# A change to a kernel

A Trainium2 kernel in raw Bass. Each change is traced through the code before it is run; then its result is given, and at the end why.

## The inputs

From the reference program:

~~~python
D_MODEL = 1024
BATCH = 1
SEQ = 256
DEPTH = 2
HEAD_DIM = 64
ROPE_THETA = 10000.0
NORM_EPS = 1e-6
Q_BLOCK = 128
NEG_INF = -1e30
NSA_Q_HEADS = 8
NSA_KV_HEADS = 2
NSA_GROUP = NSA_Q_HEADS // NSA_KV_HEADS
N_BRANCH = 3
CMP_LEN = 32
CMP_STRIDE = 16
CMP_HIDDEN = 256
SLC_LEN = 64
SLC_TOPN = 16
WIN_LEN = 512
FORCE_BONUS = 1e4
DIL_PAIRS = ((128, 1), (512, 4), (2048, 16))
DIL_N_GROUPS = len(DIL_PAIRS)
DIL_HEADS_PER_GROUP = 4
DIL_SLOT_HEADS = DIL_N_GROUPS * DIL_HEADS_PER_GROUP
DIL_MAX_WINDOW = max(w for w, _ in DIL_PAIRS)
SB_HEADS = D_MODEL // HEAD_DIM
D_FF = 2816
CONV_WIDTH = 3
NSA_Q_COLS = NSA_Q_HEADS * HEAD_DIM
NSA_KV_COLS = 2 * N_BRANCH * NSA_KV_HEADS * HEAD_DIM
NSA_GATE_COLS = NSA_Q_HEADS * N_BRANCH
DIL_COLS = 3 * DIL_SLOT_HEADS * HEAD_DIM
EVEN_IN = NSA_Q_COLS + NSA_KV_COLS + NSA_GATE_COLS + DIL_COLS
EVEN_OUT = NSA_Q_HEADS * HEAD_DIM + DIL_HEADS_PER_GROUP * HEAD_DIM
ODD_IN = 3 * SB_HEADS * HEAD_DIM
ODD_OUT = SB_HEADS * HEAD_DIM
def setup_inputs(seed: int = 0) -> dict:
    key = jax.random.key(seed)
    ks = jax.random.split(key, 13)
    n_even = (DEPTH + 1) // 2
    n_odd = DEPTH // 2
    f32 = jnp.float32
    def w(k, shape, fan_in):
        return jax.random.normal(k, shape, f32) * fan_in ** -0.5
    return {
        'x': jax.random.normal(ks[0], (BATCH, SEQ, D_MODEL), f32),
        'norm_g': 1.0 + 0.05 * jax.random.normal(ks[1], (DEPTH, 4, D_MODEL), f32),
        'even_w_in': w(ks[2], (n_even, D_MODEL, EVEN_IN), D_MODEL),
        'even_w_out': w(ks[3], (n_even, EVEN_OUT, D_MODEL), EVEN_OUT),
        'cmp_pe': 0.02 * jax.random.normal(ks[4], (n_even, 2, CMP_LEN, HEAD_DIM), f32),
        'cmp_w1': w(ks[5], (n_even, 2, CMP_LEN * HEAD_DIM, CMP_HIDDEN), CMP_LEN * HEAD_DIM),
        'cmp_w2': w(ks[6], (n_even, 2, CMP_HIDDEN, HEAD_DIM), CMP_HIDDEN),
        'odd_w_in': w(ks[7], (n_odd, D_MODEL, ODD_IN), D_MODEL),
        'odd_w_out': w(ks[8], (n_odd, ODD_OUT, D_MODEL), ODD_OUT),
        'ffn_w_up': w(ks[9], (DEPTH, D_MODEL, 2 * D_FF), D_MODEL),
        'ffn_conv_w': w(ks[10], (DEPTH, CONV_WIDTH, 2 * D_FF), CONV_WIDTH),
        'ffn_conv_b': 0.02 * jax.random.normal(ks[11], (DEPTH, 2 * D_FF), f32),
        'ffn_w_down': w(ks[12], (DEPTH, D_FF, D_MODEL), D_FF),
    }
def setup_inputs(seed=0):
    import zlib
    import numpy as np
    out = dict(_drawn_inputs(seed))
    spreads = {}
    factors = {}
    for name, (base, spread) in spreads.items():
        noise = np.random.default_rng([zlib.crc32(name.encode()), seed]).standard_normal(out[name].shape)
        drawn = base * np.exp(spread * noise) if base else spread * noise
        out[name] = jnp.asarray(drawn.astype(out[name].dtype))
    for name, factor in factors.items():
        out[name] = (out[name] * factor).astype(out[name].dtype)
    return out
~~~

## The kernel

This version passes the check below. Parts that the changes do not touch are left out, as marked.

~~~python
from contextlib import ExitStack
import numpy as np
import concourse.bass as bass
from concourse import mybir
F32 = mybir.dt.float32
F32R = mybir.dt.float32r
BF16 = mybir.dt.bfloat16
U32 = mybir.dt.uint32
ALU = mybir.AluOpType
ACT = mybir.ActivationFunctionType
AX = mybir.AxisListType
P = 128
SEQ = 256
TT = SEQ // P
D = 1024
KT = D // P
HD = 64
EPS = 1e-6
NEG = -1e30
NSA_HEADS = 8
NSA_G = 2
NSA_PER = NSA_HEADS // NSA_G
# ... lines 23 to 29 left out
CMP_H = 256
# ... lines 31 to 34 left out
SLOTS = 4
# ... lines 36 to 38 left out
SB_HEADS = 16
SCALE = HD ** -0.5
BLK = 512
UNIT = 4 * BLK
RING = 4
LOOK = 2
UP_CHUNKS = 2 * FT * P // BLK
EVEN_KT = (NSA_HEADS + SLOTS) * HD // P
STAGES = [("in0", 7 * 2 + 4), ("out0", 2 * EVEN_KT // 4), ("up0", UP_CHUNKS * 2), ("down0", 2 * FT // 4),
          ("in1", 6 * 2), ("out1", 2 * KT // 4), ("up1", UP_CHUNKS * 2), ("down1", 2 * FT // 4)]
FIRST_UNIT = {}
# ... lines 50 to 56 left out
def build(nc, x, weights, wgate, cmpw2, pe2, gpre, gpost, convw, rope, ropec, cmask, rows, masks, gcol, tri,
          out):
    ctx = ExitStack()
    with ctx:
        def sem(name):
            return ctx.enter_context(nc.semaphore(name))
# ... lines 63 to 65 left out
        xn = sb("xn", [P, TT, D])
        xpair = sb("xpair", [P, KT, 2, SEQ], F32R)
        xhi, xlo = xpair[:, :, 0, :], xpair[:, :, 1, :]
        raw = sb("raw", [P, RING, UNIT])
        whi = sb("whi", [P, RING, UNIT], F32R)
        wlo = sb("wlo", [P, RING, UNIT], F32R)
        def top(name, shape, dt=F32):
            return ctx.enter_context(nc.sbuf_tensor(name, shape, dt, side="right"))
        c_gpre = top("c_gpre", [P, D])
# ... lines 75 to 80 left out
        c_identf = top("c_identf", [P, P])
# ... lines 82 to 89 left out
        rstd = top("rstd", [P, 2, TT])
# ... lines 91 to 95 left out
        qkT = sb("qkT", [P, 18, SEQ], F32, a)
# ... lines 97 to 135 left out
        ps = ctx.enter_context(nc.psum_tensor("ps", [P, 8, BLK], F32))
        psq = ps[:, :, :].rearrange("p b (q c) -> p (b q) c", c=P)
        psh = ps[:, :, :].rearrange("p b (q c) -> p (b q) c", c=SEQ)
        HALVED = 2
        PIECES = [(0, 0, 1), (0, 1, 2), (0, 2, 4), (1, 0, 2), (1, 2, 4)]
        SPLIT_ONCE = sum(1 for _, _, b1 in PIECES if b1 < 4)
        def piece_of(i):
            u, b0, b1 = PIECES[i]
            return u, slice(b0 * BLK, b1 * BLK), b1 == 4
# ... lines 145 to 149 left out
        ROW_BANK = (4, 2, 3, 6)
        gcol_in, gpre_in, gpost_in, wg_in, tables_in, late_in = (
            sem(s + "_in") for s in ("gcol", "gpre", "gpost", "wg", "tables", "late"))
        x_in = [sem(f"x_in{t}") for t in range(TT)]
        out_done = sem("out_done")
        raw_in = [sem(f"raw_in{s}") for s in range(RING)]
        first_in = [sem(f"first_in{i}") for i in range(len(PIECES))]
        first_hi, first_lo = sem("first_hi"), sem("first_lo")
# ... lines 158 to 163 stand in the diff
            sem("pre_" + s) for s in ("sq", "ms", "rstd", "xn", "tr", "hi", "lo"))
        y_done = [sem(f"y_done{t}") for t in range(TT)]
        post_sq, post_ms, post_rstd, post_yg, post_h = (
            sem(s) for s in ("post_sq", "post_ms", "post_rstd", "post_yg", "post_h"))
        in_free_act = sem("in_free_act")
        rope_parts, staged, turned, turned_out = sem("rope_parts"), sem("staged"), sem("turned"), sem("turned_out")
        wg_pad, wg_done, gate_ready, gate_out, gate_turned, gate_tanh, gate_done = (
            sem(s) for s in ("wg_pad", "wg_done", "gate_ready", "gate_out", "gate_turned", "gate_tanh", "gate_done"))
        x2_turned, x2_out, xb_pad, xb_sum, xb_hid, xb_split = (
            sem(s) for s in ("x2_turned", "x2_out", "xb_pad", "xb_sum", "xb_hid", "xb_split"))
        hid_out, hid_turned, hid_gelu, hid_spread = (
            sem(s) for s in ("hid_out", "hid_turned", "hid_gelu", "hid_spread"))
        cmp_ready, kc_prod, kc_rot, vc_out, kc_turned, kc_out = (
            sem(s) for s in ("cmp_ready", "kc_prod", "kc_rot", "vc_out", "kc_turned", "kc_out"))
        cs_ready, cs_step, cs_exp, pc_turned, pc_out = (
            sem(s) for s in ("cs_ready", "cs_step", "cs_exp", "pc_turned", "pc_out"))
        vc_zero, kc_zero = sem("vc_zero"), sem("kc_zero")
# ... lines 181 to 187 stand in the diff
            sem("up_" + s) for s in ("tok", "staged", "turned", "copy", "sum", "ident", "tap1", "free", "gelu", "hf", "hi", "lo"))
        EVEN_STEPS = [("unit", 0, 0), ("unit", 0, 1), ("gate",), ("unit", 1, 0), ("gateT",), ("x2T",), ("unit", 1, 1),
                      ("unit", 2, 0), ("cmp1", 0, 0), ("unit", 2, 1), ("turn", 1), ("cmp1", 0, 1),
                      ("unit", 3, 0), ("cmp1", 1, 0), ("turn", 2), ("unit", 3, 1), ("cmp1", 1, 1),
                      ("unit", 4, 0), ("turn", 3), ("hidT",), ("unit", 4, 1), ("cmp2",), ("unit", 5, 0),
                      ("turn", 4), ("kcT",), ("unit", 5, 1), ("cscore",), ("unit", 6, 0), ("turn", 5),
                      ("unit", 6, 1)]
        ODD_STEPS = [("unit", c, half) for c in range(6) for half in range(2)]
        ODD_TILE = {1: 0, 2: SB_HEADS // 2, 3: 4, 4: SB_HEADS // 2 + 4}
        EVEN_ACT = 3
        EVEN_ROT = 5
        ITEMS = [("dil", 2 * pair + e, t) for pair in range(SLOTS // 2) for t in reversed(range(TT)) for e in range(2)] + \
# ... lines 200 to 215 left out
        def ends(steps, first):
            u, found = first, {}
            for step in steps:
                if step[0] in ("unit", "cmp1"):
                    u += 1
                    if step[2] == 1:
                        found[step[:2]] = u
            return found
        EVEN_END, ODD_END = ends(EVEN_STEPS, FIRST_UNIT["in0"]), ends(ODD_STEPS, FIRST_UNIT["in1"])
        TILE_MAJOR = [(c, t) for t in range(TT) for c in range(2)]
        HALF_MAJOR = [(c, t) for c in range(2) for t in range(TT)]
# ... lines 227 to 232 stand in the diff
            return 4 * ((par + 1 - layer) % 2)
        def uhalf(i):
            return slice(i * UNIT // 2, (i + 1) * UNIT // 2)
        def colhalf(c):
            return slice(c * BLK, (c + 1) * BLK)
# ... lines 238 to 245 left out
        def _(sp):
            sp.dma_start(h[:, 0, :], x[0:P, :]).then_inc(x_in[0], 16)
            for i in range(len(PIECES)):
                u, cols, done = piece_of(i)
                sp.dma_start(raw[:, u, cols], weights[u, :, cols]).then_inc(first_in[i], 16)
# ... lines 251 to 274 left out
        def _(act):
# ... lines 276 to 280 left out
            def split(slot, at, wait_used):
                act.wait_ge(raw_in[slot], 16 * (at[1] - (1 if slot < HALVED else 0)))
                if wait_used:
                    act.wait_ge(unit_used, at[0] - (RING - 1))
                act.copy(whi[:, slot, :], raw[:, slot, :]).then_inc(hi_done, 1)
            def split_half(u, i):
                slot = u % RING
                if i == 0:
                    act.wait_ge(raw_in[slot], 16 * (u // RING + 1 - (1 if slot < HALVED else 0)))
                    act.wait_ge(unit_used, u - (RING - 1))
                act.copy(whi[:, slot, uhalf(i)], raw[:, slot, uhalf(i)]).then_inc(hi_done if i else first_hi, 1)
# ... lines 292 to 295 left out
            def split_piece(i):
                u, cols, done = piece_of(i)
                act.wait_ge(first_in[i], 16)
                act.copy(whi[:, u, cols], raw[:, u, cols]).then_inc(hi_done if done else first_hi, 1)
            def row_squares(t, c):
                act.wait_ge(x_in[t], 16)
                act.activation(vbuf[:, t, colhalf(c)], h[:, t, colhalf(c)], ACT.Square, scale=D ** -0.5,
                               accum_out=meanh[:, 0, t, c:c + 1]).then_inc(pre_sq, 1)
            def row_block_hi(k):
# ... lines 305 to 307 left out
                act.activation(xhi[:, k, 0:P], ps[:, ROW_BANK[k], 0:P], ACT.Identity,
                               scale=c_gcol[:, k:k + 1]).then_inc(row_hi, 1)
            def row_half_hi(t, c):
                act.wait_ge(row_gain, 2 * t + c)
                act.copy(xhi[:, 4 * c:4 * c + 4, t * P:(t + 1) * P],
                         xn[:, t, colhalf(c)].rearrange("p (k c) -> p k c", c=P)).then_inc(row_hi, 1)
# ... lines 314 to 320 stand in the diff
                post_squares(p - 1, 1)
                pre_his(p, 0)
                squares(p, 1)
                pre_his(p, 1)
                if p < 3:
                    next_gpre(p)
                load_gain(c_gpost, gpost, p, gpost_in)
            def next_gpre(p):
                act.wait_ge(pre_xn, normed_until(p + 1, 0))
# ... lines 330 to 338 stand in the diff
                for c, t in order[:cut] if part == 0 else order[cut:]:
                    act.wait_ge(y_done[t], 2 * p + c + 1)
                    act.activation(xn[:, t, colhalf(c)], ps[:, y_bank(p, t, c), :], ACT.Square,
                                   scale=D ** -0.5, accum_out=meanh[:, 1, t, c:c + 1]).then_inc(post_sq, 1)
            def plain_stage(name, ahead=0):
                for u in range(FIRST_UNIT[name] + ahead, FIRST_UNIT[name] + dict(STAGES)[name]):
# ... lines 345 to 363 left out
            def values_out(v0, bank, c0, c1):
                for t in range(TT):
                    ins = act.activation(vbuf[:, t, v0:v0 + c1 - c0], ps[:, bank + t, c0:c1], ACT.Identity,
                                         scale=rstd[:, 0, t:t + 1])
                ins.then_inc(in_free_act, 1)
# ... lines 369 to 469 left out
            def ffn(layer):
# ... lines 471 to 473 left out
                u0, k0 = FIRST_UNIT[f"up{layer}"], layer * UP_CHUNKS
                def identities(par, at, cofs):
                    b0 = up_bank(layer, par)
# ... lines 477 to 482 left out
                    for bank in range(2):
                        if not first:
                            act.wait_ge(up_sum, 2 * (at - 1) + (2 * layer * (UP_CHUNKS - 1) + bank + 1))
                        for m in (2 * bank, 2 * bank + 1):
                            act.activation(conv[:, par, m, :], ps[:, b0 + m, 0:SEQ], ACT.Identity,
                                           scale=c_conv[:, bass.ds(cofs + (4 * m + 2), 1)],
# ... lines 489 to 503 left out
                with act.Fori(0, (UP_CHUNKS - 1) // 2) as i:
                    for j in range(2):
                        par = (1 + j) % 2
# ... lines 507 to 536 left out
            for step in ODD_STEPS:
                if step[0] == "unit":
                    split_ahead(u)
                    u += 1
                    if step == ("unit", 5, 0):
# ... lines 542 to 544 left out
                        for hd in range(2):
                            sb_log(0, hd)
                    if step[2] == 1:
                        c = step[1]
                        if c == 5:
                            for hd in range(2):
# ... lines 551 to 560 stand in the diff
                    if n + 2 < NP:
                        sb_exp(n + 2, hd)
                if n + 2 < NP:
                    for hd in range(2):
                        sb_log(n + 2, hd)
            plain_stage("out1")
# ... lines 567 to 570 left out
        def _(dve):
            def split(slot, at):
                dve.wait_ge(hi_done, at + 1)
                dve.tensor_tensor(wlo[:, slot, :], raw[:, slot, :], whi[:, slot, :].bitcast(F32),
                                  ALU.subtract).then_inc(lo_done, 1)
            def split_half(u, i):
                slot = u % RING
                before = SPLIT_ONCE + u - (FIRST_UNIT["out0"] + LOOK)
# ... lines 579 to 583 left out
                dve.tensor_tensor(wlo[:, slot, uhalf(i)], raw[:, slot, uhalf(i)], whi[:, slot, uhalf(i)].bitcast(F32),
                                  ALU.subtract).then_inc(lo_done if i else first_lo, 1)
            def split_ahead(u):
                v = u + LOOK
                if v < NUNITS:
                    split(v % RING, v)
            def pre_ms_of(p, t):
# ... lines 591 to 609 stand in the diff
                                  ALU.mult).then_inc(post_yg, 1)
            def post_ms_of(p, t):
                dve.wait_ge(post_sq, 4 * p + Y_ORDER[p].index((1, t)) + 1)
                dve.tensor_scalar(ms[:, 1, t:t + 1], meanh[:, 1, t, 0:1], meanh[:, 1, t, 1:2], EPS, ALU.add,
                                  ALU.add).then_inc(post_ms, 1)
            def post_residual(p, t):
                dve.wait_ge(post_yg, 2 * TT * p + (2 * t + 2 if Y_ORDER[p] is TILE_MAJOR else TT + t + 1))
                dve.wait_ge(post_rstd, TT * p + t + 1)
                for c in range(2):
                    dve.scalar_tensor_tensor(h[:, t, colhalf(c)], xn[:, t, colhalf(c)], rstd[:, 1, t:t + 1],
                                             h[:, t, colhalf(c)], ALU.mult, ALU.add).then_inc(post_h, 1)
            def junction(p):
                dve.wait_ge(gpost_in, 16 * (p + 1))
                post_gain(p, 0, 0)
                if Y_ORDER[p] is HALF_MAJOR:
                    post_gain(p, 0, 1)
                post_ms_of(p, 0)
# ... lines 627 to 632 stand in the diff
                    post_gain(p, 0, 1)
                post_ms_of(p, 1)
                post_gain(p, 1, 1)
                post_residual(p, 1)
                if p < 3:
# ... lines 638 to 641 left out
            def split_piece(i):
                u, cols, done = piece_of(i)
# ... lines 644 to 647 left out
                dve.tensor_tensor(wlo[:, u, cols], raw[:, u, cols], whi[:, u, cols].bitcast(F32),
                                  ALU.subtract).then_inc(lo_done if done else first_lo, 1)
            def row_block_lo(k):
# ... lines 651 to 654 left out
                dve.scalar_tensor_tensor(xlo[:, k, 0:P], ps[:, ROW_BANK[k], 0:P], c_gcol[:, k:k + 1],
                                         xhi[:, k, 0:P].bitcast(F32), ALU.mult, ALU.subtract).then_inc(row_lo, 1)
            def row_half_gain(t, c):
                dve.wait_ge(pre_tr, 2 * t + c + 1)
                dve.tensor_tensor(xn[:, t, colhalf(c)].rearrange("p (k c) -> p k c", c=P),
                                  ps[:, T_BANK[0] + 2 * t + c, :].rearrange("p (k c) -> p k c", c=P),
                                  c_gcol[:, 4 * c:4 * c + 4].unsqueeze(2).to_broadcast([P, 4, P]),
                                  ALU.mult).then_inc(row_gain, 1)
            def row_half_lo(t, c):
                dve.wait_ge(row_gain, 2 * t + c)
                dve.wait_ge(row_hi, ROW_K + 2 * t + c)
                tok = slice(t * P, (t + 1) * P)
                dve.tensor_tensor(xlo[:, 4 * c:4 * c + 4, tok], xn[:, t, colhalf(c)].rearrange("p (k c) -> p k c", c=P),
                                  xhi[:, 4 * c:4 * c + 4, tok].bitcast(F32), ALU.subtract).then_inc(row_lo, 1)
# ... lines 669 to 685 left out
            def rotate(c):
                bank = 2 * (c % 2)
# ... lines 688 to 691 left out
                for t in range(TT):
# ... lines 693 to 695 left out
                    half = HD // 2
# ... lines 697 to 885 left out
            def ffn(layer):
                u0, k0 = FIRST_UNIT[f"up{layer}"], layer * UP_CHUNKS
                def sums(par, at):
                    for bank in range(2):
                        b0 = up_bank(layer, par) + 2 * bank
# ... lines 891 to 894 left out
                def taps(par, at, cofs):
                    b0 = up_bank(layer, par)
# ... lines 897 to 930 left out
            def sb_softplus(n, hd):
                sp = sb_sp[:, n % 3, hd]
                dve.wait_ge(sb_ln, 2 * n + hd + 1)
                dve.scalar_tensor_tensor(sp, ps[:, sb_bank(n) + hd, 0:384], 0.0, sp, ALU.max,
                                         ALU.add).then_inc(sb_spd, 1)
            def sb_out(n):
                dve.wait_ge(sb_pv, n + 1)
                dve.tensor_copy(xhi[:, n, :], ps[:, 6 + n % 2, 0:SEQ]).then_inc(sb_ohi, 1)
                dve.wait_ge(sb_ohi, n + 1)
                dve.tensor_tensor(xlo[:, n, :], ps[:, 6 + n % 2, 0:SEQ], xhi[:, n, :].bitcast(F32),
                                  ALU.subtract).then_inc(sb_olo, 1)
            u = FIRST_UNIT["in1"]
            for step in ODD_STEPS:
                if step[0] == "unit":
                    split_ahead(u)
                    u += 1
                    if step == ("unit", 5, 0):
                        for hd in range(2):
                            sb_minus_abs(0, hd)
                        for hd in range(2):
                            sb_softplus(0, hd)
                        for hd in range(2):
# ... lines 953 to 962 stand in the diff
                for hd in range(2):
                    if 1 <= n and n + 1 < NP:
                        sb_softplus(n + 1, hd)
                    if n + 2 < NP:
                        sb_minus_abs(n + 2, hd)
# ... lines 968 to 973 left out
        def _(pool):
            pool.memset(c_mask[:, 0:2, :], 0.0).then_inc(warm_set, 1)
            pool.memset(mhalf[:], -0.5).then_inc(half_set, 1)
            pool.memset(c_identf[:], 0.0).then_inc(ident_zero, 1)
# ... lines 978 to 986 left out
            def power(p, which, t, ready, done):
                pool.wait_ge(ready, TT * p + t + 1)
                pool.tensor_tensor(rstd[:, which, t:t + 1], ms[:, which, t:t + 1], mhalf[:], ALU.pow).then_inc(done, 1)
# ... lines 990 to 992 left out
            pool.tensor_scalar(rstdh[:], rstd[:, 0, :], 0.5, None, ALU.mult).then_inc(half_rstd, 1)
            pool.wait_ge(tables_in, 16 * TABLES)
            for t in range(TT):
                pool.tensor_scalar(c_rope[:, :, :, t, :], c_rope[:, :, :, t, :], rstd[:, 0, t:t + 1], None,
                                   ALU.mult).then_inc(rope_set, 1)
# ... lines 998 to 1023 left out
            def ffn(layer):
                k0 = layer * UP_CHUNKS
                def hidden(par, at, tile):
                    pool.wait_ge(up_gelu, k0 + 1 + at)
                    pool.tensor_tensor(hidf[:, par], act_g[:, par], conv[:, par, 2:4, :], ALU.mult).then_inc(up_hf, 1)
                    pool.wait_ge(up_hi, k0 + 1 + at)
                    pool.tensor_tensor(hid_lo[:, tile, :], hidf[:, par], hid_hi[:, tile, :].bitcast(F32),
                                       ALU.subtract).then_inc(up_lo, 1)
# ... lines 1032 to 1040 left out
            pool.tensor_copy(tri_r, c_tri[:]).then_inc(tri_cast, 1)
            def sb_split(n, hd):
# ... lines 1043 to 1047 left out
                pool.tensor_tensor(sb_splo[:, n % 2, hd], sb_sp[:, n % 3, hd], sb_sphi[:, n % 2, hd].bitcast(F32),
                                   ALU.subtract).then_inc(sb_spl, 1)
            for n in range(NP):
                for hd in range(2):
                    sb_split(n, hd)
            junction(2)
            ffn(1)
        @block.tensor
        def _(pe):
            def pre(p, t):
# ... lines 1058 to 1064 stand in the diff
                pe.matmul(out, s_hi, m_lo, start=False, stop=False, skip_group_check=shared)
                return pe.matmul(out, s_lo, m_hi, start=False, stop=stop, skip_group_check=shared)
            def tile_block(slot, b, kt, ohi, olo, t, out, start, stop):
                cols, tok = slice(b * BLK, (b + 1) * BLK), slice(t * P, (t + 1) * P)
                return three(out, ohi[:, kt, tok], olo[:, kt, tok], whi[:, slot, cols], wlo[:, slot, cols], start, stop)
            def token_block(slot, b, kt, ohi, olo, banks, start, stop):
                for t in range(TT):
                    ins = tile_block(slot, b, kt, ohi, olo, t, ps[:, banks[t], :], start, stop)
                return ins
            def in_unit(u, bank, half):
                slot = u % RING
                pe.wait_ge(lo_done, u + 1)
                for b in range(4):
                    kt = 4 * half + b
                    ins = token_block(slot, b, kt, xhi, xlo, (bank, bank + 1), kt == 0, kt == KT - 1)
                ins.then_inc(unit_used, 1)
            def channel_blocks(slot, par, half):
                for m in range(4):
# ... lines 1083 to 1090 stand in the diff
                channel_blocks(u % RING, par, half)
            def first_units(u0, p, bank=0, tile_ready=None):
                def products(x, w, u, blocks, t):
                    for b in blocks:
                        kt = 4 * (u - u0) + b
                        ins = pe.matmul(ps[:, bank + t, :], x[:, kt, t * P:(t + 1) * P],
                                        w[:, u % RING, b * BLK:(b + 1) * BLK], start=kt == 0 and x is xhi and w is whi,
# ... lines 1098 to 1103 stand in the diff
                    pe.wait_ge(pre_lo, normed_until(p, t) + u - u0 + 1)
                    return products(xlo, whi, u, range(4), t)
                for t in range(TT):
                    for u in (u0, u0 + 1):
                        pe.wait_ge(lo_done, u + 1)
                        high(u, range(4), t)
                        products(xhi, wlo, u, range(4), t)
                    low(u0, t)
                    if t == 0:
                        pre(p, 1)
                    ins = low(u0 + 1, t)
                    if t == TT - 1:
                        ins.then_inc(unit_used, 2)
                    elif tile_ready is not None:
                        ins.then_inc(tile_ready, 1)
            def rows_turned(t):
                pe.wait_ge(x_in[t], 16)
                for c in range(2):
                    for k in range(4 * c, 4 * c + 4):
                        at = 4 * ROW_BANK[k] if 4 * t + c == 0 else 4 * T_BANK[0] + 8 * t + k
# ... lines 1124 to 1129 left out
            def row_units():
                def products(x, w, kts, t, start=False, stop=False):
                    for kt in kts:
                        u, b = kt // 4, kt % 4
                        ins = pe.matmul(ps[:, t, :], x[:, kt, t * P:(t + 1) * P], w[:, u, b * BLK:(b + 1) * BLK],
                                        start=start and kt == kts[0], stop=stop and kt == kts[-1])
                    return ins
                def kts_of(i):
                    u, b0, b1 = PIECES[i]
                    return range(4 * u + b0, 4 * u + b1)
                def high(i):
                    kts = kts_of(i)
# ... lines 1142 to 1171 left out
                products(xhi, whi, range(4, 8), 1)
                products(xhi, wlo, range(4, 8), 1)
                pe.wait_ge(row_lo, ROW_T1 + 1)
                products(xlo, whi, range(4, 8), 1, stop=True).then_inc(unit_used, 2)
            def out_blocks(name, p, kts, ohi, olo, first, last, ready=None, tiles=range(TT)):
                u0 = FIRST_UNIT[name]
                for blk in range(first, last):
                    c, kt, u, b = blk // kts, blk % kts, u0 + blk // 4, blk % 4
                    if b == 0 or blk == first:
                        pe.wait_ge(lo_done, u + 1)
                    if ready is not None and c == 0:
                        ready(kt, tiles)
                    for t in tiles:
# ... lines 1185 to 1191 stand in the diff
                        else:
                            ins.then_inc(unit_used, 1)
            def out_proj(name, p, kts, ohi, olo, first, ready=None):
                tail = 2 * kts - 8
                out_blocks(name, p, kts, ohi, olo, first, tail, ready)
                for t in range(TT):
                    out_blocks(name, p, kts, ohi, olo, max(first, tail), 2 * kts, ready, (t,))
# ... lines 1199 to 1203 left out
            def dil_qk(n):
                t = ITEMS[n][2]
                w, tok = P * (t + 1), slice(t * P, (t + 1) * P)
# ... lines 1207 to 1215 left out
                for e in range(2):
                    o = s_half(n + e)
                    pe.matmul(psh[:, o:o + 2, 0:w], c_identb[:], msk[:, 0:2, :], start=False, stop=True,
                              skip_group_check=True)
                    pe.matmul(psh[:, o + 2, 0:w], c_identb[:], msk[:, 2, :], start=False, stop=True,
                              skip_group_check=True).then_inc(it_scores, 1)
            def nsa_qk(n):
                _, j, t = ITEMS[n]
                o, w = s_half(n), P * (t + 1)
                tok = slice(t * P, (t + 1) * P)
# ... lines 1226 to 1232 left out
                for g in range(NSA_G):
                    ins = pe.matmul(psh[:, o + 2 * g:o + 2 * g + 2, w - P:w], c_identb[:],
                                    c_mask[:, 0:1, P:SEQ].to_broadcast([P, 2, P]), start=False, stop=True,
                                    skip_group_check=True)
                ins.then_inc(it_scores, 1)
            def it_turn(n):
# ... lines 1239 to 1247 left out
                blk = 0
# ... lines 1249 to 1282 left out
            def nsa_values(n):
                _, j, t = ITEMS[n]
                o = tile_out(n, n)
                pe.matmul(o, vc[:, 2 * j:2 * j + 2, :].rearrange("p m d -> p (m d)"), pcT[:, t, :], start=True, stop=False,
                          skip_group_check=True)
# ... lines 1288 to 1296 left out
            for step in EVEN_STEPS:
# ... lines 1298 to 1351 left out
                elif step[0] == "cmp1":
                    kind, half = step[1:]
# ... lines 1354 to 1357 left out
                    for b in range(8):
                        kt = 8 * half + b
                        cols = slice(b * CMP_H, (b + 1) * CMP_H)
# ... lines 1361 to 1409 left out
            for n in range(2, ND, 2):
# ... lines 1411 to 1415 left out
                if n == 2:
                    pe.wait_ge(in_free_act, EVEN_ACT)
# ... lines 1418 to 1431 left out
            def operand(kt, tiles):
                pe.wait_ge(ot_lo, kt + 1)
            pe.wait_ge(it_exp, exps_until(NI - 1))
            out_blocks("out0", 0, EVEN_KT, xhi, xlo, 0, 1, operand)
            it_turn(NI - 1)
# ... lines 1437 to 1444 stand in the diff
                def up_chunk(par, slots, at):
                    b0 = up_bank(layer, par)
                    for half in range(2):
                        slot = slots[half]
                        pe.wait_ge(lo_done, at[half] + 1)
                        for m in range(4):
                            for b in range(4):
                                kt = 4 * half + b
                                cols = slice(b * BLK + m * P, b * BLK + (m + 1) * P)
                                pe.matmul(ps[:, b0 + m, :], whi[:, slot, cols], xpair[:, kt].rearrange("p a c -> p (a c)"),
                                          start=kt == 0, stop=kt == KT - 1, skip_group_check=True)
                                ins = pe.matmul(ps[:, b0 + m, 0:SEQ], wlo[:, slot, cols], xhi[:, kt, :], start=False,
                                                stop=kt == KT - 1, skip_group_check=True)
                        ins.then_inc(unit_used, 1)
                first_units(u0, 2 * layer + 1, UP_BANK[layer], up_tok)
# ... lines 1460 to 1464 left out
                with pe.Fori(0, (UP_CHUNKS - 1) // 2) as i:
                    for j in range(2):
                        v = u0 + 2 + 2 * j
                        if j == 1:
                            pe.wait_ge(up_free, 1 + k0 + 2 * i + 1)
                        else:
                            pe.wait_ge(up_free, 1 + k0 + 2 * i)
                        up_chunk((1 + j) % 2, (v % RING, (v + 1) % RING), (4 * i + v, 4 * i + v + 1))
                pe.wait_ge(up_free, 1 + k0 + UP_CHUNKS - 1)
                out_proj(f"down{layer}", 2 * layer + 1, FT, hid_hi, hid_lo, 0,
                         lambda kt, tiles: pe.wait_ge(up_lo, k0 + kt // 2 + 1))
            ffn(0)
            def sb_scores(n):
                for hd in range(2):
                    bank = sb_bank(n) + hd
                    if n >= 3:
                        pe.wait_ge(sb_prob, 2 * (n - 3) + hd + 1)
                    pe.matmul(psq[:, 4 * bank:4 * bank + 3:2, :], c_identb[:],
                              c_mask[:, NG:NG + 1, 0:P].to_broadcast([P, 2, P]), start=True, stop=False,
                              skip_group_check=True)
                for keys, toks in ((slice(0, P), slice(0, SEQ)), (slice(P, SEQ), slice(P, SEQ))):
                    for hd in range(2):
                        rows, c0 = slice(HD * hd, HD * hd + HD), keys.start + toks.start
                        ins = pe.matmul(ps[:, sb_bank(n) + hd, c0:c0 + toks.stop - toks.start],
                                        qkT[rows, NP + n, keys], qkT[rows, n, toks], start=False, stop=False,
                                        skip_group_check=True)
                ins.then_inc(sb_z, 1)
            def sb_sums(n):
                s = sb_bank(n)
                for hd in range(2):
                    pe.wait_ge(sb_spl, 2 * n + hd + 1)
                    for part in (sb_sphi, sb_splo):
                        pe.matmul(ps[:, s + hd, 0:384], tri_r[:, 0, :], part[:, n % 2, hd, :], start=False, stop=False,
                                  skip_group_check=True)
                        ins = pe.matmul(ps[:, s + hd, P:SEQ], tri_r[:, 1, :], part[:, n % 2, hd, SEQ:SEQ + P],
                                        start=False, stop=part is sb_splo, skip_group_check=True)
# ... lines 1501 to 1510 left out
                                    stop=True)
                ins.then_inc(sb_pv, 1)
            pre(2, 0)
            u = FIRST_UNIT["in1"]
            for step in ODD_STEPS:
# ... lines 1516 to 1522 stand in the diff
                            pe.wait_ge(in_free_act, EVEN_ACT + 1)
                        else:
                            pe.wait_ge(turned_out, EVEN_ROT + c - 2)
# ... lines 1526 to 1532 stand in the diff
            def pairs(kt, tiles):
                pe.wait_ge(sb_olo, kt + 1)
            pe.wait_ge(tri_cast, 1)
            for n in range(NP):
                if n >= NP - 2:
                    pe.wait_ge(sb_prob, 2 * (NP - 2))
                    first = 2 * (n - (NP - 2))
# ... lines 1540 to 1547 stand in the diff
                    sb_scores(n + 3)
            out_blocks("out1", 2, KT, xhi, xlo, 0, 2, pairs, (1,))
            sb_values(NP - 1)
            out_blocks("out1", 2, KT, xhi, xlo, 2, 4, pairs, (1,))
            out_proj("out1", 2, KT, xhi, xlo, 4, pairs)
            ffn(1)
def lay_out(x, norm_g, even_w_in, even_w_out, cmp_pe, cmp_w1, cmp_w2, odd_w_in, odd_w_out, ffn_w_up, ffn_conv_w,
            ffn_conv_b, ffn_w_down):
    f32 = np.float32
    def blocks_in(w):
        k, n = w.shape
        v = w.reshape(k // (4 * P), 4, P, n // BLK, BLK)
        return v.transpose(3, 0, 2, 1, 4).reshape(-1, P, UNIT)
    def blocks_out(w):
        k, n = w.shape
        v = w.reshape(k // P, P, n // BLK, BLK).transpose(2, 0, 1, 3).reshape(-1, 4, P, BLK)
# ... lines 1564 to 1569 left out
    pair = [e for i in range(NSA_PER) for e in (i, NSA_PER + i)]
# ... lines 1571 to 1627 left out
~~~

## The check

Each version is built for the chip and then run in the instruction-level simulator with its race detector on. The run must end, and the outputs must be finite and agree with the reference within bounds. A version can fail by a data race, a semaphore race, a deadlock, NaN or inf, wrong values, a read of memory that it has not written, or a refusal by the build. The simulator fills memory that was never written with NaN and refuses most reads of bytes that still belong to an earlier tile.

## Change 1, to the kernel above

~~~diff
--- before.py
+++ after.py
@@ -158,6 +158,7 @@
         hi_done, lo_done, unit_used = sem("hi_done"), sem("lo_done"), sem("unit_used")
         half_set, mask_cast = sem("half_set"), sem("mask_cast")
         warm_set, ident_zero, ident_set = sem("warm_set"), sem("ident_zero"), sem("ident_set")
+        pre_hg, lead_tr, lead_hi = sem("pre_hg"), sem("lead_tr"), sem("lead_hi")
         row_gain, row_hi, row_lo, half_rstd, rope_set = (
             sem(s) for s in ("row_gain", "row_hi", "row_lo", "half_rstd", "rope_set"))
         pre_sq, pre_ms, pre_rstd, pre_xn, pre_tr, pre_hi, pre_lo = (
@@ -181,7 +182,7 @@
         it_scores, it_max, it_exp, it_coef, it_scaled, it_turned, it_pT0, it_pT1, it_pv, ot_hi, ot_lo = (
             sem("it_" + s) for s in ("scores", "max", "exp", "coef", "scaled", "turned", "pT0", "pT1", "pv", "ot_hi",
                                      "ot_lo"))
-        tri_cast = sem("tri_cast")
+        tri_cast, qk_copy = sem("tri_cast"), sem("qk_copy")
         sb_z, sb_absd, sb_exp1, sb_ln, sb_spd, sb_sph, sb_spl, sb_cum, sb_prob, sb_pv, sb_ohi, sb_olo = (
             sem("sb_" + s) for s in ("z", "absd", "exp1", "ln", "spd", "sph", "spl", "cum", "prob", "pv", "ohi", "olo"))
         up_tok, up_staged, up_turned, up_copy, up_sum, up_ident, up_tap1, up_free, up_gelu, up_hf, up_hi, up_lo = (
@@ -227,6 +228,9 @@
         Y_ORDER = [TILE_MAJOR, HALF_MAJOR, HALF_MAJOR, HALF_MAJOR]
         T_BANK = (4, 4, 4, 0)
         UP_BANK = (2, 6)
+        LEAD = 2
+        def lead_rows(p):
+            return ps[:, T_BANK[p] + 3, 0:LEAD * P].rearrange("p (k c) -> p k c", c=P)
         def y_bank(p, t, c):
             return 2 * (1 - t) + c if p == 0 else (0, 2, 4)[p - 1] + 2 * t + c
         def up_bank(layer, par):
@@ -314,7 +318,8 @@
             def squares(p, t):
                 for c in range(2):
                     act.wait_ge(post_h, 2 * ((p - 1) * TT + t) + c + 1)
-                    act.activation(xn[:, t, colhalf(c)], h[:, t, colhalf(c)], ACT.Square, scale=D ** -0.5,
+                    spare = xn[:, t, colhalf(c)] if t or c else ps[:, T_BANK[p], :]
+                    act.activation(spare, h[:, t, colhalf(c)], ACT.Square, scale=D ** -0.5,
                                    accum_out=meanh[:, 0, t, c:c + 1]).then_inc(pre_sq, 1)
             def pre(p):
                 squares(p, 0)
@@ -330,9 +335,14 @@
                 load_gain(c_gpre, gpre, p + 1, gpre_in)
             def pre_his(p, t):
                 for c in range(2):
+                    k0 = 0
+                    if t == 0 and c == 0:
+                        k0 = LEAD
+                        act.wait_ge(lead_tr, p)
+                        act.copy(xhi[:, 0:LEAD, 0:P], lead_rows(p)).then_inc(lead_hi, 1)
                     act.wait_ge(pre_tr, 2 * (p * TT + t) + c + 1)
-                    act.copy(xhi[:, 4 * c:4 * c + 4, t * P:(t + 1) * P],
-                             ps[:, T_BANK[p] + 2 * t + c, :].rearrange("p (k c) -> p k c", c=P)).then_inc(pre_hi, 1)
+                    act.copy(xhi[:, 4 * c + k0:4 * c + 4, t * P:(t + 1) * P],
+                             ps[:, T_BANK[p] + 2 * t + c, k0 * P:].rearrange("p (k c) -> p k c", c=P)).then_inc(pre_hi, 1)
             def post_squares(p, part):
                 order = Y_ORDER[p]
                 cut = 2 if p == 0 else 3
@@ -551,10 +561,16 @@
                                 sb_exp(1, hd)
                             for hd in range(2):
                                 sb_log(1, hd)
+                        act.wait_ge(unit_used, ODD_END["unit", c])
                         if c in (0, 5):
-                            act.wait_ge(unit_used, ODD_END["unit", c])
+                            bank = 6 if c == 5 else 0
                             act.copy(vbuf[:, :, (c // 5) * BLK:(c // 5 + 1) * BLK],
-                                     ps[:, 2 * (c % 2):2 * (c % 2) + 2, :]).then_inc(in_free_act, 1)
+                                     ps[:, bank:bank + 2, :]).then_inc(in_free_act, 1)
+                        else:
+                            for pair in range(2):
+                                b0 = 4 * (c % 2) + 2 * pair
+                                act.mul(xn[:, c % 2, pair * BLK:(pair + 1) * BLK].rearrange("p (m c) -> p m c", c=SEQ),
+                                        ps[:, b0:b0 + 2, SEQ:2 * SEQ], SCALE if c % 2 else 1.0).then_inc(qk_copy, 1)
             for n in range(NP):
                 for hd in range(2):
                     sb_weights(n, hd)
@@ -591,19 +607,33 @@
                 dve.wait_ge(pre_sq, 2 * (p * TT + t + 1))
                 dve.tensor_scalar(ms[:, 0, t:t + 1], meanh[:, 0, t, 0:1], meanh[:, 0, t, 1:2], EPS, ALU.add,
                                   ALU.add).then_inc(pre_ms, 1)
+            def pre_gain(p):
+                dve.wait_ge(gpre_in, 16 * p)
+                dve.wait_ge(post_h, 2 * (p - 1) * TT + 1)
+                dve.tensor_tensor(xn[:, 0, 0:BLK], h[:, 0, 0:BLK], c_gpre[:, 0:BLK], ALU.mult).then_inc(pre_hg, 1)
             def pre_normed(p, t):
-                dve.wait_ge(gpre_in, 16 * p)
                 dve.wait_ge(pre_rstd, p * TT + t + 1)
                 for c in range(2):
-                    dve.scalar_tensor_tensor(xn[:, t, colhalf(c)], h[:, t, colhalf(c)], rstd[:, 0, t:t + 1],
-                                             c_gpre[:, colhalf(c)], ALU.mult, ALU.mult).then_inc(pre_xn, 1)
+                    if t == 0 and c == 0:
+                        dve.wait_ge(pre_hg, p)
+                        ins = dve.tensor_scalar(xn[:, 0, 0:BLK], xn[:, 0, 0:BLK], rstd[:, 0, 0:1], None, ALU.mult)
+                    else:
+                        ins = dve.scalar_tensor_tensor(xn[:, t, colhalf(c)], h[:, t, colhalf(c)], rstd[:, 0, t:t + 1],
+                                                       c_gpre[:, colhalf(c)], ALU.mult, ALU.mult)
+                    ins.then_inc(pre_xn, 1)
             def pre_los(p, t):
                 tok = slice(t * P, (t + 1) * P)
                 for c in range(2):
+                    k0 = 0
+                    if t == 0 and c == 0:
+                        k0 = LEAD
+                        dve.wait_ge(lead_hi, p)
+                        dve.tensor_tensor(xlo[:, 0:LEAD, tok], lead_rows(p), xhi[:, 0:LEAD, tok].bitcast(F32),
+                                          ALU.subtract)
                     dve.wait_ge(pre_hi, normed_until(p, t) + c + 1)
-                    dve.tensor_tensor(xlo[:, 4 * c:4 * c + 4, tok],
-                                      ps[:, T_BANK[p] + 2 * t + c, :].rearrange("p (k c) -> p k c", c=P),
-                                      xhi[:, 4 * c:4 * c + 4, tok].bitcast(F32), ALU.subtract).then_inc(pre_lo, 1)
+                    dve.tensor_tensor(xlo[:, 4 * c + k0:4 * c + 4, tok],
+                                      ps[:, T_BANK[p] + 2 * t + c, k0 * P:].rearrange("p (k c) -> p k c", c=P),
+                                      xhi[:, 4 * c + k0:4 * c + 4, tok].bitcast(F32), ALU.subtract).then_inc(pre_lo, 1)
             def post_gain(p, c, t):
                 dve.wait_ge(post_sq, 4 * p + Y_ORDER[p].index((c, t)) + 1)
                 dve.tensor_tensor(xn[:, t, colhalf(c)], ps[:, y_bank(p, t, c), :], c_gpost[:, colhalf(c)],
@@ -627,6 +657,7 @@
                 post_gain(p, 1, 0)
                 post_residual(p, 0)
                 if p < 3:
+                    pre_gain(p + 1)
                     pre_ms_of(p + 1, 0)
                     pre_normed(p + 1, 0)
                 if Y_ORDER[p] is TILE_MAJOR:
@@ -953,10 +984,14 @@
                             sb_minus_abs(1, hd)
                     if step[1] in ODD_TILE and step[2] == 1:
                         c = step[1]
-                        dve.wait_ge(unit_used, ODD_END["unit", c])
-                        b0 = 4 * (c % 2)
-                        dve.tensor_scalar(qkT[:, ODD_TILE[c]:ODD_TILE[c] + 4, :], psh[:, b0:b0 + 4, :],
-                                          SCALE if c % 2 else 1.0, None, ALU.mult).then_inc(turned_out, 1)
+                        for pair in range(2):
+                            b0, tile = 4 * (c % 2) + 2 * pair, ODD_TILE[c] + 2 * pair
+                            dve.wait_ge(qk_copy, 2 * (c - 1) + pair + 1)
+                            ins = dve.scalar_tensor_tensor(
+                                qkT[:, tile:tile + 2, :], ps[:, b0:b0 + 2, 0:SEQ], SCALE if c % 2 else 1.0,
+                                xn[:, c % 2, pair * BLK:(pair + 1) * BLK].rearrange("p (m c) -> p m c", c=SEQ),
+                                ALU.mult, ALU.add)
+                        ins.then_inc(turned_out, 1)
             for hd in range(2):
                 sb_softplus(1, hd)
             for n in range(NP + 2):
@@ -1058,7 +1093,12 @@
                 for c in range(2):
                     pe.wait_ge(pre_xn, normed_until(p, t) + c + 1)
                     for k in range(4 * c, 4 * c + 4):
-                        ins = pe.transpose(psq[:, 4 * T_BANK[p] + 8 * t + k, :], xn[:, t, k * P:(k + 1) * P], c_identf[:])
+                        at = 4 * T_BANK[p] + 8 * t + k
+                        if t == 0 and k < LEAD:
+                            at += 12
+                        ins = pe.transpose(psq[:, at, :], xn[:, t, k * P:(k + 1) * P], c_identf[:])
+                        if t == 0 and k == LEAD - 1:
+                            ins.then_inc(lead_tr, 1)
                     ins.then_inc(pre_tr, 1)
             def three(out, s_hi, s_lo, m_hi, m_lo, start, stop, shared=False):
                 pe.matmul(out, s_hi, m_hi, start=start, stop=False, skip_group_check=shared)
@@ -1083,8 +1123,10 @@
                     for b in range(4):
                         kt = 4 * half + b
                         cols = slice(b * BLK + m * P, b * BLK + (m + 1) * P)
-                        ins = three(psh[:, 4 * par + m, :], whi[:, slot, cols], wlo[:, slot, cols],
-                                    xhi[:, kt, :], xlo[:, kt, :], kt == 0 and m % 2 == 0, kt == KT - 1, True)
+                        pe.matmul(ps[:, 4 * par + m, :], whi[:, slot, cols], xpair[:, kt].rearrange("p a c -> p (a c)"),
+                                  start=kt == 0, stop=kt == KT - 1, skip_group_check=True)
+                        ins = pe.matmul(ps[:, 4 * par + m, 0:SEQ], wlo[:, slot, cols], xhi[:, kt, :], start=False,
+                                        stop=kt == KT - 1, skip_group_check=True)
                 ins.then_inc(unit_used, 1)
             def channel_unit(u, par, half):
                 pe.wait_ge(lo_done, u + 1)
@@ -1098,6 +1140,10 @@
                                         stop=kt == KT - 1 and x is xlo)
                     return ins
                 def high(u, blocks, t):
+                    if t == 0 and u == u0:
+                        pe.wait_ge(lead_hi, p)
+                        products(xhi, whi, u, blocks[0:LEAD], t)
+                        blocks = blocks[LEAD:]
                     pe.wait_ge(pre_hi, normed_until(p, t) + u - u0 + 1)
                     return products(xhi, whi, u, blocks, t)
                 def low(u, t):
@@ -1185,7 +1231,9 @@
                         ins = tile_block(u % RING, b, kt, ohi, olo, t, ps[:, y_bank(p, t, c), :], kt == 0, kt == kts - 1)
                         if kt == kts - 1:
                             ins.then_inc(y_done[t], 1)
-                    if b == 3 and tiles[-1] == TT - 1:
+                        if blk == kts and b == 0 and t == 0:
+                            ins.then_inc(unit_used, 1)
+                    if b == 3 and tiles[-1] == TT - 1 and blk + 1 != kts:
                         if kt == kts - 1:
                             pe.wait_ge(y_done[TT - 1], 2 * p + c + 1)
                             pe.sem_inc(unit_used, 1)
@@ -1437,8 +1485,12 @@
             nsa_values(NI - 2)
             out_blocks("out0", 0, EVEN_KT, xhi, xlo, 1, 3, operand)
             nsa_values(NI - 1)
-            out_blocks("out0", 0, EVEN_KT, xhi, xlo, 3, 5, operand)
-            out_proj("out0", 0, EVEN_KT, xhi, xlo, 5, operand)
+            out_blocks("out0", 0, EVEN_KT, xhi, xlo, 3, 4, operand)
+            out_blocks("out0", 0, EVEN_KT, xhi, xlo, 4, 5, operand, (0,))
+            out_blocks("out0", 0, EVEN_KT, xhi, xlo, 6, 7, operand, (0,))
+            out_blocks("out0", 0, EVEN_KT, xhi, xlo, 5, 6, operand, (0,))
+            out_blocks("out0", 0, EVEN_KT, xhi, xlo, 7, 12, operand, (0,))
+            out_blocks("out0", 0, EVEN_KT, xhi, xlo, 4, 12, operand, (1,))
             def ffn(layer):
                 pre(2 * layer + 1, 0)
                 u0, k0 = FIRST_UNIT[f"up{layer}"], layer * UP_CHUNKS
@@ -1516,7 +1568,7 @@
                 if step[0] == "unit":
                     c, half = step[1:]
                     if c == 5:
-                        pe.wait_ge(turned_out, EVEN_ROT + (2 if half == 0 else 4))
+                        pe.wait_ge(turned_out, EVEN_ROT + 3 + half)
                         sb_scores(half)
                     if c >= 2 and half == 0:
                         if c == 2:
@@ -1526,7 +1578,7 @@
                     if c in ODD_TILE:
                         channel_unit(u, c % 2, half)
                     elif c == 5:
-                        in_unit(u, 2, half)
+                        in_unit(u, 6, half)
                     elif half == 1:
                         first_units(u - 1, 2)
                     u += 1
@@ -1540,8 +1592,9 @@
                     out_blocks("out1", 2, KT, xhi, xlo, first, first + 2, pairs, (0,))
                 sb_sums(n)
                 if n == 0:
+                    sb_scores(2)
+                if n == 1:
                     pe.wait_ge(in_free_act, EVEN_ACT + 2)
-                    sb_scores(2)
                 if n >= 1:
                     sb_values(n - 1)
                 if n + 3 < NP:
~~~

### Trace

1. The hunks in order.
- New semaphores: `pre_hg`, `lead_tr`, `lead_hi`, `qk_copy`.
- `LEAD = 2` and `lead_rows(p)`: bank `T_BANK[p] + 3`, columns 0 to 255.
- `squares`: the dump for t=0, c=0 moves from `xn` to PSUM bank `T_BANK[p]`.
- `pre_his`, `pre_los`, `pre` and `high`: k = 0, 1 of tile 0 take their own path through `lead_rows`.
- `pre_gain`/`pre_normed`: `xn[:, 0, 0:512]` gets its gain early and `rstd` later.
- Odd q/k: `channel_blocks` fills four whole banks per `par`; ACT stages the low half in `xn`; DVE adds it.
- `out_blocks`: one `unit_used` increment moves.
- `out0`: blocks are reordered, tile 0 first.
- Odd attention: the value unit moves to banks 6 and 7, and the waits around `sb_scores` change.

2. Dump into PSUM. `T_BANK` gives bank 4 for p=1 and p=2, and bank 0 for p=3. Could PE be in that bank? During junction p-1, PE works on tile 1 outputs. `y_bank` puts these in banks 0, 1 (p-1=0), 2, 3 (p-1=1) and 4, 5 (p-1=2), so none is shared. The later transposes into the bank follow `pre_sq`, `pre_ms`, `pre_rstd`, `pre_xn`. The output is fp32, which the Trainium skill's PSUM page allows ScalarE to write. Closed by that chain.

3. Early gain. `pre_gain(p)` waits `post_h` at 2(p-1)·2+1, that is 1, 5, 9. Each junction adds four increments, so this is exactly tile 0, c=0. That residual has then read `xn` and written `h`. Could ACT still be writing `xn[:, 0, 0:512]`? `post_squares` for (0,0) precedes `post_gain` through `post_sq`, and the later dump no longer goes there. `c_gpre` is reloaded only after `pre_xn` covers p, which follows `pre_hg`. `pre_hg` reaches p on the p-th call. For c=1, `h` is ordered through `post_h`, ACT and `pre_rstd`. No hazard remains.

4. Lead transposes. For t=0, `at += 12` sends k = 0, 1 to psq 4·T+12 and 4·T+13, bank T+3, which matches `lead_rows`. k = 2, 3 stay in bank T at columns 256 to 511, matching `k0 * P:`. `lead_tr` counts 1, 2, 3 for p=1, 2, 3. While ACT reads bank T+3, PE writes banks T and T+1.
For p=3, bank T+3 is 3, which held y(0,1). Its readers, `post_squares` (1,0) and `post_gain(2, 1, 0)`, finish before `post_h`, hence before `pre_xn`. For p=1 and p=2 it is bank 7, outside the y banks.

5. Does `pre(p, 1)`, whose c=1 writes psq 4·T+12 to 4·T+15, overwrite lead rows too early? In `first_units`, `low(u0, 0)` runs first and waits `pre_lo` at normed_until+1. DVE gives that increment on the operation after the lead subtraction, which itself waited `lead_hi`. The lead subtraction has no increment of its own. The skill describes VectorE as strict FIFO, so the later increment covers the earlier write. `high` takes kt 0, 1 after `lead_hi` and kt 2, 3 after `pre_hi`; start stays on kt=0. Overwriting `xhi` follows `lead_tr`, which follows PE's earlier reads. Ordered.

6. Odd channels. c=1 uses banks 4..7, c=2 0..3, c=3 4..7, c=4 0..3. Each m owns a bank, so `start=kt == 0` clears only its own group. The moving operand is 512 columns, hi then lo. Columns 0..255 get whi·xhi + wlo·xhi, and 256..511 get whi·xlo. ACT multiplies the second part by SCALE or 1.0; DVE scales the first likewise and adds. Banks `b0, b0+1` feed tiles `tile, tile+1`, the same order as before.
c=1 enters banks 4..7 after `first_units` waited for every `pre_lo` of p=2, so the transposes there are read. c=2 waits the c=0 copy, `EVEN_ACT + 1`. c=3 and c=4 wait turned_out +1 and +2.

7. Do ACT and DVE collide in a bank? DVE pair 0 waits `qk_copy` 2(c-1)+1, so ACT has left banks b0 and b0+1 and is in b0+2 and b0+3. DVE pair 1 waits 2(c-1)+2. The staging `xn[:, c % 2]` is reused by c=3 after ACT sees `ODD_END` for c=3, and PE began c=3 only after c=1's `turned_out`. The same holds for c=4 over c=2. Each VectorE operation has one PSUM tensor.

8. Can ACT's new wait at every c deadlock? At step (c,1), ACT has already split units up to u+2. PE needs only those splits and `turned_out` from c-2. No cycle.

9. Attention banks. `sb_bank` is not printed. `sb_scores(0)` waits +3 (c=3, banks 4..7 drained) and `sb_scores(1)` waits +4 (banks 0..3 drained). All of banks 0..5 are therefore clear of q/k by the time `sb_scores(2)` runs. The value unit's banks 6, 7 follow the +3 wait. Its ACT copy reads 6:8. `sb_values(0)` in 6+n%2 comes at n=1, after the wait for `EVEN_ACT + 2`. Closed for the printed banks.

10. `unit_used`. For `out1` kts=8: block 7 no longer increments, and block 8, b=0, t=0 does. It runs after block 7 for both tiles. Increments: block 3, block 8, block 11, block 15, four in all. For kts=6 or 22, block kts has b=2, so nothing moves.
`out0` has 12 blocks in three units: block 3 increments on both tiles, then tile 1 increments at 7 and 11, three in all. Block 11 waits `y_done[1]` at 2, reached by blocks 5 and 11 of tile 1. Each tile visits every (c, kt) once, start first.

11. Block 6 of tile 0 now writes bank 3 before `ot_lo` reaches 6. Could bank 3 still hold the last item's output? `tile_out` is left out. PE has waited `it_exp` for every item before the first `out0` block, which covers the softmax reads of scores. The printed lines put no output tile in bank 3. Block 6 reads kt=0, already waited for. This stays the least certain place.

12. No fault follows from the printed lines. The riskiest access is the shared lead bank, closed by `low(u0, t)` before `pre(p, 1)`; bank 3 at block 6 rests on unseen placement. The forecast is a pass.

Verdict before the run: it passes the check (chance of passing: 82 in 100).

### Result

The version passed the check. It also gave the right result on a Trainium2 chip.

## Why change 1 passed

A near version failed with a data race:

~~~text
PsumBankConflict: PSUM bank conflict (core 0): Activation READ(ps) and the earlier PE WRITE(ps) both use PSUM bank 4, partitions 0-31, and nothing orders them: the earlier instruction is PE instruction #834 and engine Activation is only synchronized with PE instructions through #832.
Prior Instruction I-3574 :  PE Matmult out=[dt.float32@ps_set+2432:[[4096, 128], [1, 128]]] in=[dt.float32@c_identf_set:[[128, 128], [1, 128]], dt.float32@xn_set+384:[[2048, 128], [1, 128]]] start_tensor_calc=True stop_tensor_calc=True is_transpose=True tile_size=(128, 128) tile_position=(0, 0)  update:S[pre_tr]++1
[cut]
~~~

From that version to this one (the hunks that bear on the fault; one other is left out):

~~~diff
--- before.py
+++ after.py
@@ -229,4 +229,7 @@
         T_BANK = (4, 4, 4, 0)
         UP_BANK = (2, 6)
+        LEAD = 2
+        def lead_rows(p):
+            return ps[:, T_BANK[p] + 3, 0:LEAD * P].rearrange("p (k c) -> p k c", c=P)
         def y_bank(p, t, c):
             return 2 * (1 - t) + c if p == 0 else (0, 2, 4)[p - 1] + 2 * t + c
@@ -335,8 +338,7 @@
                     k0 = 0
                     if t == 0 and c == 0:
-                        k0 = 2
+                        k0 = LEAD
                         act.wait_ge(lead_tr, p)
-                        act.copy(xhi[:, 0:2, 0:P],
-                                 ps[:, T_BANK[p], 0:2 * P].rearrange("p (k c) -> p k c", c=P)).then_inc(lead_hi, 1)
+                        act.copy(xhi[:, 0:LEAD, 0:P], lead_rows(p)).then_inc(lead_hi, 1)
                     act.wait_ge(pre_tr, 2 * (p * TT + t) + c + 1)
                     act.copy(xhi[:, 4 * c + k0:4 * c + 4, t * P:(t + 1) * P],
@@ -623,8 +625,14 @@
                 tok = slice(t * P, (t + 1) * P)
                 for c in range(2):
+                    k0 = 0
+                    if t == 0 and c == 0:
+                        k0 = LEAD
+                        dve.wait_ge(lead_hi, p)
+                        dve.tensor_tensor(xlo[:, 0:LEAD, tok], lead_rows(p), xhi[:, 0:LEAD, tok].bitcast(F32),
+                                          ALU.subtract)
                     dve.wait_ge(pre_hi, normed_until(p, t) + c + 1)
-                    dve.tensor_tensor(xlo[:, 4 * c:4 * c + 4, tok],
-                                      ps[:, T_BANK[p] + 2 * t + c, :].rearrange("p (k c) -> p k c", c=P),
-                                      xhi[:, 4 * c:4 * c + 4, tok].bitcast(F32), ALU.subtract).then_inc(pre_lo, 1)
+                    dve.tensor_tensor(xlo[:, 4 * c + k0:4 * c + 4, tok],
+                                      ps[:, T_BANK[p] + 2 * t + c, k0 * P:].rearrange("p (k c) -> p k c", c=P),
+                                      xhi[:, 4 * c + k0:4 * c + 4, tok].bitcast(F32), ALU.subtract).then_inc(pre_lo, 1)
             def post_gain(p, c, t):
                 dve.wait_ge(post_sq, 4 * p + Y_ORDER[p].index((c, t)) + 1)
@@ -1086,6 +1094,9 @@
                     pe.wait_ge(pre_xn, normed_until(p, t) + c + 1)
                     for k in range(4 * c, 4 * c + 4):
-                        ins = pe.transpose(psq[:, 4 * T_BANK[p] + 8 * t + k, :], xn[:, t, k * P:(k + 1) * P], c_identf[:])
-                        if t == 0 and k == 1:
+                        at = 4 * T_BANK[p] + 8 * t + k
+                        if t == 0 and k < LEAD:
+                            at += 12
+                        ins = pe.transpose(psq[:, at, :], xn[:, t, k * P:(k + 1) * P], c_identf[:])
+                        if t == 0 and k == LEAD - 1:
                             ins.then_inc(lead_tr, 1)
                     ins.then_inc(pre_tr, 1)
~~~

The easiest place to break was ACT copying the first two transposed row blocks while PE is still transposing the next two. The deciding rule, from the Trainium skill's PSUM page and the message, is that two engines must not be in one PSUM bank and quadrant unordered, even at different columns.

In the near version all four transposes of tile 0's first half went to bank `T_BANK[p]`, and ACT read that bank straight after `act.wait_ge(lead_tr, p)`. The message names the PE write at `ps_set+2432` from `xn_set+384`. 2432 is 4·512 + 384, so it is k=3 in bank 4. ACT was ordered only through #832, which is k=1 when #834 is k=3. The reader is therefore the lead copy to `xhi`, the one ACT read of that bank between the waits for `lead_tr` and `pre_tr`.

Here `at += 12` puts k=0 and 1 at psq 4T+12 and 4T+13, in bank T+3, and `lead_rows(p)` reads them there. Meanwhile PE writes banks T and T+1. PE returns to bank T+3 only in `pre(p, 1)`, which follows `low(u0, t)` and its wait on `pre_lo`. DVE increments `pre_lo` after the lead subtraction, and that subtraction waited for `lead_hi`.

The trace in hindsight. Step 4 decided it, by recounting the banks, with step 5 for the reuse of bank T+3. Step 8 is false where it says PE "needs only those splits and `turned_out` from c-2": c=2 waits `in_free_act` at `EVEN_ACT + 1`, and c=5 with half 1 waits `turned_out` at `EVEN_ROT + 4`, which c=4 supplies. ACT and DVE finish c=4 without needing c=5, so no cycle follows.

Step 8 also rests on ACT's left-out `split_ahead`, step 9 on the left-out `sb_bank`, and step 11 on the left-out `tile_out`. The pass settles the bank 3 doubt of step 11 for the checker; the chip run gave right values.

To carry over. When a consumer on another engine is released after only part of a group of PSUM writes, check that the writes still to come land in a different bank or quadrant, or wait for that consumer, and that the borrowed bank's next write waits for every reader.
